# A change to a kernel

A Trainium2 kernel in Tile for eight cores. Each change is traced through the code before it is run; then its result is given, and at the end why.

## The reference

~~~python
import math
import jax, jax.numpy as jnp
from jax import lax
import numpy as np
D_MODEL = 1024
BATCH = 1
SEQ = 1024
DEPTH = 2
N_MIXERS = 2
EXPAND = 2
E = EXPAND * D_MODEL
A_HEADS = 4
A_DH = E // A_HEADS
A_CONV = 4
QKV_BLOCK = 4
CHUNK = 64
B_CONV = 3
PLE_DIM = 256
N_A = (DEPTH + 1) // 2
N_B = DEPTH // 2
ALPHA = (2.0 * DEPTH) ** 0.25
BETA = (8.0 * DEPTH) ** -0.25
LN_EPS = 1e-5
GN_EPS = 1e-6
kernel_name = "hybrid_mlstm_shortconv_deepnorm"
def _layer_norm(x, g, b):
    xf = x.astype(jnp.float32)
    mu = jnp.mean(xf, axis=-1, keepdims=True)
    var = jnp.mean(jnp.square(xf - mu), axis=-1, keepdims=True)
    y = (xf - mu) * lax.rsqrt(var + LN_EPS) * g.astype(jnp.float32) + b.astype(jnp.float32)
    return y.astype(x.dtype)
def _causal_dwconv(u, w):
    K = w.shape[0]
    return lax.conv_general_dilated(
        u, w[:, None, :].astype(u.dtype), window_strides=(1,), padding=[(K - 1, 0)],
        dimension_numbers=("NWC", "WIO", "NWC"), feature_group_count=u.shape[-1])
def _blockdiag(u, w):
    g, blk, _ = w.shape
    ub = u.reshape(u.shape[:-1] + (g, blk))
    return jnp.einsum("bsgi,gio->bsgo", ub, w.astype(u.dtype)).reshape(u.shape)
def _mlstm_cell(q, k, v, i_pre, f_pre):
    Bsz, S, _ = q.shape
    nc = S // CHUNK
    def heads(t):
        return t.astype(jnp.float32).reshape(Bsz, nc, CHUNK, A_HEADS, A_DH).transpose(1, 0, 3, 2, 4)
    def gates(t):
        return t.astype(jnp.float32).reshape(Bsz, nc, CHUNK, A_HEADS).transpose(1, 0, 3, 2)
    qh = heads(q)
    kh = heads(k) * (A_DH ** -0.5)
    vh = heads(v)
    ig = gates(i_pre)
    lf = jax.nn.log_sigmoid(gates(f_pre))
    causal = jnp.tril(jnp.ones((CHUNK, CHUNK), dtype=bool))
    def body(carry, xs):
        C, n, m = carry
        qc, kc, vc, igc, lfc = xs
        a = jnp.cumsum(lfc, axis=-1)
        Dm = a[..., :, None] - a[..., None, :] + igc[..., None, :]
        Dm = jnp.where(causal, Dm, -jnp.inf)
        g = a + m[..., None]
        mj = jnp.maximum(g, jnp.max(Dm, axis=-1))
        sc = jnp.einsum("bhjd,bhsd->bhjs", qc, kc) * jnp.exp(Dm - mj[..., None])
        inter = jnp.exp(g - mj)
        num = jnp.einsum("bhjs,bhsd->bhjd", sc, vc) \
            + inter[..., None] * jnp.einsum("bhjk,bhvk->bhjv", qc, C)
        den = jnp.sum(sc, axis=-1) + inter * jnp.einsum("bhjk,bhk->bhj", qc, n)
        h = num / jnp.maximum(jnp.abs(den), jnp.exp(-mj))[..., None]
        aL = a[..., -1]
        ws = aL[..., None] - a + igc
        m_new = jnp.maximum(aL + m, jnp.max(ws, axis=-1))
        decay = jnp.exp(ws - m_new[..., None])
        carry_scale = jnp.exp(aL + m - m_new)
        C_new = carry_scale[..., None, None] * C + jnp.einsum("bhsv,bhsk->bhvk", vc * decay[..., None], kc)
        n_new = carry_scale[..., None] * n + jnp.einsum("bhs,bhsk->bhk", decay, kc)
        return (C_new, n_new, m_new), h
    init = (jnp.zeros((Bsz, A_HEADS, A_DH, A_DH), jnp.float32),
            jnp.zeros((Bsz, A_HEADS, A_DH), jnp.float32),
            jnp.zeros((Bsz, A_HEADS), jnp.float32))
    _, hs = lax.scan(body, init, (qh, kh, vh, ig, lf))
    return hs.transpose(1, 0, 3, 2, 4).reshape(Bsz, S, A_HEADS, A_DH)
def _mlstm_branch(x, w_in, conv_w, conv_b, w_q, w_k, w_v, b_i, b_f, gn_w, skip, w_out):
    Bsz, S, _ = x.shape
    proj = x @ w_in.astype(x.dtype)
    xm, o_pre, z, gts = jnp.split(proj, [E, 2 * E, 3 * E], axis=-1)
    i_pre = gts[..., :A_HEADS] + b_i.astype(x.dtype)
    f_pre = gts[..., A_HEADS:] + b_f.astype(x.dtype)
    xc = jax.nn.silu(_causal_dwconv(xm, conv_w) + conv_b.astype(x.dtype))
    q = _blockdiag(xc, w_q)
    k = _blockdiag(xc, w_k)
    v = _blockdiag(xm, w_v)
    h = _mlstm_cell(q, k, v, i_pre, f_pre)
    mu = jnp.mean(h, axis=-1, keepdims=True)
    var = jnp.mean(jnp.square(h - mu), axis=-1, keepdims=True)
    hn = ((h - mu) * lax.rsqrt(var + GN_EPS)).reshape(Bsz, S, E) * gn_w.astype(jnp.float32)
    y = (jax.nn.sigmoid(o_pre.astype(jnp.float32)) * hn
         + skip.astype(jnp.float32) * xc.astype(jnp.float32)) * jax.nn.silu(z.astype(jnp.float32))
    return y.astype(x.dtype) @ w_out.astype(x.dtype)
def _shortconv_branch(x, w_in, conv_w, w_out):
    proj = x @ w_in.astype(x.dtype)
    bg, cg, hx, z = jnp.split(proj, 4, axis=-1)
    u = _causal_dwconv(cg * hx, conv_w)
    y = jax.nn.silu(z) * bg * u
    return y @ w_out.astype(x.dtype)
def setup_float32(seed: int = 0) -> dict:
    key = jax.random.key(0)
    ks = jax.random.split(key, 24)
    nrm = jax.random.normal
    f32 = jnp.float32
    return {
        "x": nrm(ks[0], (BATCH, SEQ, D_MODEL), f32),
        "p": nrm(ks[1], (DEPTH, BATCH, SEQ, PLE_DIM), f32),
        "a_w_in": nrm(ks[2], (N_A, D_MODEL, 3 * E + 2 * A_HEADS), f32) * D_MODEL ** -0.5,
        "a_conv_w": nrm(ks[3], (N_A, A_CONV, E), f32) * A_CONV ** -0.5,
        "a_conv_b": 0.01 * nrm(ks[4], (N_A, E), f32),
        "a_w_q": nrm(ks[5], (N_A, E // QKV_BLOCK, QKV_BLOCK, QKV_BLOCK), f32) * QKV_BLOCK ** -0.5,
        "a_w_k": nrm(ks[6], (N_A, E // QKV_BLOCK, QKV_BLOCK, QKV_BLOCK), f32) * QKV_BLOCK ** -0.5,
        "a_w_v": nrm(ks[7], (N_A, E // QKV_BLOCK, QKV_BLOCK, QKV_BLOCK), f32) * QKV_BLOCK ** -0.5,
        "a_b_i": 0.1 * nrm(ks[8], (N_A, A_HEADS), f32),
        "a_b_f": jnp.linspace(3.0, 6.0, A_HEADS, dtype=f32)[None, :] + 0.1 * nrm(ks[9], (N_A, A_HEADS), f32),
        "a_gn_w": 1.0 + 0.02 * nrm(ks[10], (N_A, E), f32),
        "a_skip": 1.0 + 0.02 * nrm(ks[11], (N_A, E), f32),
        "a_w_out": nrm(ks[12], (N_A, E, D_MODEL), f32) * (E ** -0.5) * BETA,
        "b_w_in": nrm(ks[13], (N_B, D_MODEL, 4 * E), f32) * D_MODEL ** -0.5,
        "b_conv_w": nrm(ks[14], (N_B, B_CONV, E), f32) * B_CONV ** -0.5,
        "b_w_out": nrm(ks[15], (N_B, E, D_MODEL), f32) * (E ** -0.5) * BETA,
        "ln_g": 1.0 + 0.02 * nrm(ks[16], (DEPTH, D_MODEL), f32),
        "ln_b": 0.02 * nrm(ks[17], (DEPTH, D_MODEL), f32),
        "ple_w": nrm(ks[18], (DEPTH, PLE_DIM, D_MODEL), f32) * PLE_DIM ** -0.5,
        "ple_gate_w": nrm(ks[19], (DEPTH, D_MODEL, D_MODEL), f32) * D_MODEL ** -0.5,
    }
def reference_float32(x, p, a_w_in, a_conv_w, a_conv_b, a_w_q, a_w_k, a_w_v, a_b_i, a_b_f, a_gn_w,
              a_skip, a_w_out, b_w_in, b_conv_w, b_w_out, ln_g, ln_b, ple_w, ple_gate_w):
    for i in range(DEPTH):
        j = i // N_MIXERS
        if i % N_MIXERS == 0:
            y = _mlstm_branch(x, a_w_in[j], a_conv_w[j], a_conv_b[j], a_w_q[j], a_w_k[j], a_w_v[j],
                              a_b_i[j], a_b_f[j], a_gn_w[j], a_skip[j], a_w_out[j])
        else:
            y = _shortconv_branch(x, b_w_in[j], b_conv_w[j], b_w_out[j])
        x = _layer_norm(ALPHA * x + y, ln_g[i], ln_b[i])
        gate = jax.nn.sigmoid(x @ ple_gate_w[i].astype(x.dtype))
        x = x + gate * (p[i].astype(x.dtype) @ ple_w[i].astype(x.dtype))
    return x
_drawn_inputs = setup_float32
def setup_float32(seed=0):
    import zlib
    import numpy as np
    out = dict(_drawn_inputs(seed))
    spreads = {}
    factors = {'a_conv_b': 8.0, 'a_b_i': 64.0, 'a_gn_w': 47.093, 'a_skip': 43.168}
    for name, (base, spread) in spreads.items():
        noise = np.random.default_rng([zlib.crc32(name.encode()), seed]).standard_normal(out[name].shape)
        drawn = base * np.exp(spread * noise) if base else spread * noise
        out[name] = __import__('jax').numpy.asarray(drawn.astype(out[name].dtype))
    for name, factor in factors.items():
        out[name] = (out[name] * factor).astype(out[name].dtype)
    return out
def setup_inputs():
    return {k: jnp.asarray(v).astype(jnp.bfloat16) for k, v in setup_float32(0).items()}
def reference(**inputs):
    out = reference_float32(**{k: v.astype(jnp.float32) for k, v in inputs.items()})
    return jax.tree.map(lambda v: v.astype(jnp.bfloat16), out)
~~~

## The kernel

This version passes the check below. Parts that the changes do not touch are left out, as marked.

~~~python
import contextlib
from concourse import bass, mybir
from concourse.kernels.custom_comms.operand import DstId, remote_transfer
from concourse.libnrt import (
    PhysicalAddress,
    get_dma_mask_from_physical,
    logical_to_physical_core_id,
)
from concourse.masks import make_identity
BF = mybir.dt.bfloat16
F32 = mybir.dt.float32
ALU = mybir.AluOpType
ACT = mybir.ActivationFunctionType
ALPHA = 4.0 ** 0.25
LN_EPS = 1e-5
GN_EPS = 1e-6
PAD = 4
def input_shard_spec():
    return {}
def kernel(tc, ins, outs):
    nc = tc.nc
    SP = nc.sync
    P = 128
    x_in, p_in = ins["x"][0], ins["p"]
    a_w = ins["a_w_in"][0].rearrange("(k p) n -> p k n", p=P)
    b_w = ins["b_w_in"][0].rearrange("(k p) n -> p k n", p=P)
    out = outs[0]
    spid = nc.sync.partition_id()
    vpid = nc.vector.partition_id()
    vpar = vpid % 2
    with contextlib.ExitStack() as st:
        W = st.enter_context(tc.tile_pool(name="W", bufs=1, side="left"))
        PS = st.enter_context(tc.tile_pool(name="PS", bufs=8, space=bass.MemoryType.PSUM))
        def bank(name):
            return PS.tile([P, 512], F32, name=name, tag="bank")
        def bank16(name):
            return PS.tile([P, 1024], BF, name=name, tag="bank")
        st.enter_context(tc.manual_schedule())
        vpid2 = (vpid // 2) * 2 + 1 - vpid % 2
        V_, S_, G_ = nc.vector, nc.scalar, nc.gpsimd
        mm = nc.tensor.matmul
        yall = W.tile([P, 2, 4, 4, 64], BF, name="yall")
        halo = W.tile([P, 12, 64], BF, name="halo")
        XO = 2 * (PAD + 1024)
        rx = W.tile([P, XO + 2048 + 4096], BF, name="rx")
        xm_o = rx[:, 0:XO].rearrange("p (c t) -> p c t", c=2)
        xc_o = rx[:, XO : XO + 2048].rearrange("p (c t) -> p c t", c=2)
        xT1 = rx[:, XO + 2048 : XO + 6144].rearrange("p (b k t) -> p b k t", b=8, k=8)
        ident = W.tile([P, P], BF, name="ident")
        identf = W.tile([P, P], F32, name="identf")
        rows = W.tile([P, P], BF, name="rows")
        rows2 = W.tile([P, P], BF, name="rows2")
        pen2 = W.tile([P, 2, 64], F32, name="pen2")
        vec2 = W.tile([P, P], F32, name="vec2")
        vall = W.tile([P, 7, 16], F32, name="vall")
        wsel = W.tile([P, 3, 4, 4], BF, name="wsel")
        wraw = W.tile([P, 3, 4, 4], BF, name="wraw")
        gb = W.tile([P, 2], BF, name="gb")
        pn = W.tile([P, 2, 256], BF, name="pn")
        epst = W.tile([P, 1], F32, name="epst")
        onesf = W.tile([P, P], F32, name="onesf")
        ones = W.tile([P, P], BF, name="ones")
        o512 = W.tile([P, P], BF, name="o512")
        o1024 = W.tile([P, P], BF, name="o1024")
        tri = W.tile([P, P], F32, name="tri")
        bdm = W.tile([P, 32, 4], BF, name="bdm")
        vecs = W.tile([P, 7, 4], F32, name="vecs")
        gnh = W.tile([P, 4], F32, name="gnh")
        lng2 = W.tile([P, 2, 8, 64], BF, name="lng2")
        lnb2 = W.tile([P, 2, 8, 64], BF, name="lnb2")
        xoT = W.tile([P, 8, P], BF, name="xoT")
        pTt = W.tile([P, 2, 2, P], BF, name="pTt")
        pleA = W.tile([P, 8, P], BF, name="pleA")
        pleB = W.tile([P, 8, P], BF, name="pleB")
        w_pl = W.tile([P, 2, 2, 1024], BF, name="w_pl")
        w_outA = W.tile([P, 16, 1024], BF, name="w_outA", tag="wo", bufs=1)
        w_gA = W.tile([P, 8, 1024], BF, name="w_gA", tag="wg", bufs=1)
        stX = contextlib.ExitStack()
        stL = contextlib.ExitStack()
        stE = contextlib.ExitStack()
        E = stE.enter_context(tc.tile_pool(name="E", bufs=1, side="right"))
        xT = E.tile([P, 8, 512], BF, name="xT")
        xown = E.tile([P, 8, 64], BF, name="xown")
        xTo = E.tile([P, 8, 8, 64], BF, name="xTo")
        w_xm = E.tile([P, 8, 256], BF, name="w_xm")
        w_g = E.tile([P, 8, 2], BF, name="w_g")
        w_o = E.tile([P, 8, 512], BF, name="w_o")
        w_z = E.tile([P, 8, 512], BF, name="w_z")
        Xp = stX.enter_context(tc.tile_pool(name="Xp", bufs=1, side="right"))
        xn = Xp.tile([P, 4, 1024], BF, name="xn")
        xn1 = Xp.tile([64, 1024], BF, name="xn1")
        nc.vector.memset(rows[:], 0.0)
        spid2 = (spid // 2) * 2 + 1 - spid % 2
        sh = spid // 2
        xr = x_in.rearrange("(b p) d -> p b d", p=P)
        for b in range(2):
            SP.dma_start(out=xn[:, b, :], in_=xr[:, b, :])
        SP.dma_start(out=xn1[:], in_=x_in[bass.ds(spid * 64 + 512, 64), :])
        SP.dma_start(out=xn[:, 2:4, :], in_=xr[:, 2:4, :])
        SP.dma_start(out=w_xm[:], in_=a_w[:, :, bass.ds(spid * 256, 256)])
        flatv = lambda nm: ins[nm].rearrange("u (c p) -> (u c) p", p=P)
        SP.dma_start(out=rows[0:64, :], in_=ins["a_conv_w"][0].rearrange("t (c p) -> (t c) p", p=P))
        SP.dma_start(out=rows[64:80, :], in_=flatv("a_conv_b"))
        SP.dma_start(out=rows[80:96, :], in_=flatv("a_gn_w"))
        SP.dma_start(out=rows[96:112, :], in_=flatv("a_skip"))
        SP.dma_start(out=w_g[:, :, 0:1], in_=a_w[:, :, bass.ds(sh + 6144, 1)])
        SP.dma_start(out=w_g[:, :, 1:2], in_=a_w[:, :, bass.ds(sh + 6148, 1)])
        AQ = nc.gpsimd
        gpid = nc.gpsimd.partition_id()
        gpar = gpid % 2
        V_.memset(ones[:], 1.0)
        pw = bank("warm")
        def warm_pe(n):
            for i in range(n):
                mm(pw[:, 0:P], lhsT=ones[:], rhs=ones[:], start=True, stop=True)
        warm_pe(20)
        make_identity(nc, ident[:])
        cc = st.enter_context(tc.collective(
            replica_groups=[list(range(8))], shared_outs=[rx[:], yall[:], halo[:]], sems=14))
        s_x, s_xm, s_xc, s_y0, s_y1, s_h, *s_f = cc.sems
        for j, nm in ((0, "a_w_q"), (1, "a_w_k"), (2, "a_w_v")):
            src = ins[nm][0].rearrange("(c g) i o -> (g i) c o", g=32)
            AQ.dma_start(out=wraw[:, j], in_=src[:, bass.ds((gpid // 2) * 4, 4), :])
        AQ.dma_start(out=gb[:, 0:1], in_=ins["a_b_i"][0, bass.ds(gpid // 2, 1)].partition_broadcast(P))
        AQ.dma_start(out=gb[:, 1:2], in_=ins["a_b_f"][0, bass.ds(gpid // 2, 1)].partition_broadcast(P))
        def transposes(b):
            pt = bank16("pt")
            for k in range(8):
                nc.tensor.transpose(pt[:, k * P : (k + 1) * P], xn[:, b, k * P : (k + 1) * P], ident[:])
            dst = xT[:, :, b * P : (b + 1) * P]
            src = pt[:].rearrange("p (k t) -> p k t", k=8)
            if b % 2:
                S_.copy(dst, src)
            else:
                V_.tensor_copy(dst, src)
        transposes(0)
        transposes(1)
        pt = bank16("pt1")
        for k in range(8):
            nc.tensor.transpose(pt[:, k * 64 : (k + 1) * 64], xn1[:, k * P : (k + 1) * P], ident[0:64, 0:64])
        V_.tensor_copy(xown[:], pt[:, 0:512].rearrange("p (k t) -> p k t", k=8))
        inc_x = cc.remote_dma_broadcast_einops(rx[:, XO + 2048 : XO + 6144].rearrange("p (b f) -> p b f", b=8),
                                               xown[:].rearrange("p k t -> p (k t)"),
                                               remote_sem=s_x, repeat="R p f -> S p R f")
        G_.memset(w_z[0:1, 0, 0:1], 0.0)
        for w_t, base in ((w_z, 4096), (w_o, 2048)):
            SP.dma_start(out=w_t[:, :, 0:256], in_=a_w[:, :, bass.ds(spid * 256 + base, 256)])
            SP.dma_start(out=w_t[:, :, 256:512], in_=a_w[:, :, bass.ds(spid2 * 256 + base, 256)])
        V_.memset(bdm[:], 1.0)
        V_.memset(epst[:], LN_EPS)
        V_.memset(onesf[:], 1.0)
        V_.memset(o512[:], 1.0 / 512)
        V_.memset(o1024[:], 1.0 / 1024)
        V_.memset(halo[:, 8:12, :], 0.0)
        V_.memset(rows2[:], 0.0)
        V_.memset(pen2[:], 0.0)
        G_.affine_select(out=tri[:], in_=onesf[:], pattern=[[1, P]], compare_op=ALU.is_ge,
                         fill=0.0, base=0, channel_multiplier=-1)
        make_identity(nc, identf[:])
        G_.affine_select(out=bdm[:], in_=bdm[:], pattern=[[-4, 32], [0, 4]], compare_op=ALU.is_ge,
                         fill=0.0, base=0, channel_multiplier=1)
        G_.affine_select(out=bdm[:], in_=bdm[:], pattern=[[4, 32], [0, 4]], compare_op=ALU.is_ge,
                         fill=0.0, base=3, channel_multiplier=-1)
        G_.affine_select(out=pen2[:], in_=pen2[:], pattern=[[64, 2], [1, 64]], compare_op=ALU.is_ge,
                         fill=1e30, base=0, channel_multiplier=-1)
        gblk = (2 * (gpid % 4) + gpid // 4, 8 + 2 * (gpid % 4) + 1 - gpid // 4)
        for v in range(2):
            AQ.dma_start(out=pn[64 * v : 64 * v + 64],
                         in_=p_in[:, 0, bass.ds(gblk[v] * 64, 64), :].rearrange("l t d -> t l d"))
        AQ.dma_start(out=rows2[0:16, :], in_=flatv("ln_g"))
        AQ.dma_start(out=rows2[16:32, :], in_=flatv("ln_b"))
# ... lines 172 to 174 left out
        wob = ins["b_w_out"][0].rearrange("(k p) n -> p k n", p=P)
        SP.dma_start(out=w_pl[:], in_=ins["ple_w"].rearrange("l (k p) n -> p l k n", p=P))
        L = stL.enter_context(tc.tile_pool(name="L1", bufs=1, side="left"))
        xm = L.tile([P, 2, PAD + 1024], BF, name="xm")
        xc = L.tile([P, 2, 1024], BF, name="xc")
        V_.memset(xm[:, :, 0:PAD], 0.0)
        def proj_xm(th, cs=range(2)):
            for c in cs:
                pp = bank("pxm")
                for k in range(8):
                    mm(pp[:], lhsT=w_xm[:, k, c * P : (c + 1) * P], rhs=x_th(th, k),
                       start=k == 0, stop=k == 7)
                S_.copy(xm[:, c, PAD + th * 512 : PAD + (th + 1) * 512], pp[:])
        par_view = lambda t: t.rearrange("p k (m u r) -> p k m u r", u=2, r=64)
        x_th = lambda th, k: xT1[:, :, k, :] if th else xT[:, k, :]
        def own_x(th):
            src = xT1.rearrange("p (m u) k r -> p k m u r", u=2) if th else par_view(xT[:])
            G_.tensor_copy(xTo[:, :, 4 * th : 4 * th + 4, :], src[:, :, :, bass.ds(gpar, 1), :])
        warm_pe(8)
        for b in range(2, 4):
            transposes(b)
        warm_pe(14)
        proj_xm(0)
        own_x(0)
        pt = bank16("ptv")
        nc.tensor.transpose(pt[:, 0:P], rows[:], ident[:])
        V_.tensor_copy(vall[:].rearrange("p a c -> p (a c)"), pt[:, 0:112])
        V_.tensor_copy(vecs[:, :, 0:2], vall[:, :, bass.ds(vpid * 2, 2)])
        V_.tensor_copy(vecs[:, :, 2:4], vall[:, :, bass.ds(vpid2 * 2, 2)])
        cw = lambda c, t: vecs[:, t, c : c + 1]
        cb = lambda c: vecs[:, 4, c : c + 1]
        skp = lambda c: vecs[:, 6, c : c + 1]
        bcw = lambda t, c: vec2[:, 32 + 16 * t + c : 33 + 16 * t + c]
        def conv(th, c):
            tag, nb = ("f32a", 2) if th == 0 else (("f32b", 1), ("f32c", 1))[c]
            acc = L.tile([P, 512], F32, name="acc", tag=tag, bufs=nb)
            for t in (3, 2, 1, 0):
                o = PAD - 3 + t + th * 512
                if t == 3:
                    V_.tensor_scalar_mul(acc[:], xm[:, c, o : o + 512], cw(c, t))
                else:
                    V_.scalar_tensor_tensor(out=acc[:], in0=xm[:, c, o : o + 512], scalar=cw(c, t),
                                            in1=acc[:], op0=ALU.mult, op1=ALU.add)
            return acc
        def silu_xc(th, c, acc):
            S_.activation(xc[:, c, th * 512 : (th + 1) * 512], acc[:], ACT.Silu, bias=cb(c))
        stX.close()
        L = stL.enter_context(tc.tile_pool(name="L", bufs=1, side="left", reuse_waits="tile"))
        cc.wait_inc(s_x, inc_x, acquire=[rx[:, XO + 2048 : XO + 6144]])
        own_x(1)
        wqT = L.tile([P, 4, P], BF, name="wqT")
        wkT = L.tile([P, 4, P], BF, name="wkT")
        wvB = L.tile([P, 4, P], BF, name="wvB")
        Mq = L.tile([P, 4, P], BF, name="Mq")
        G_.tensor_copy(wsel[:, :, 0:2, :], wraw[:, :, bass.ds(gpar * 2, 2), :])
        G_.tensor_copy(wsel[:, :, 2:4, :], wraw[:, :, bass.ds(2 - gpar * 2, 2), :])
        bds = [wvB] + [L.tile([P, 4, P], BF, name="bd", bufs=2) for _ in range(2)]
        for j, bd in ((2, wvB), (0, bds[1]), (1, bds[2])):
            for c in range(4):
                G_.tensor_tensor(out=bd[:, c, :].rearrange("p (g o) -> p g o", o=4), in0=bdm[:],
                                 in1=wsel[:, j, c : c + 1, :].to_broadcast([P, 32, 4]), op=ALU.mult)
        a00 = conv(0, 0)
        proj_xm(1, (0,))
        pg = bank("pg")
        for b in range(4):
            for k in range(8):
                mm(pg[:, 2 * b : 2 * b + 2], lhsT=xT[:, k, b * P : (b + 1) * P], rhs=w_g[:, k, :],
                   start=k == 0, stop=k == 7)
        for b in range(8):
            for k in range(8):
                o = 64 * (b % 2)
                mm(pg[o : o + 64, 8 + 2 * (b // 2) : 10 + 2 * (b // 2)], lhsT=xT1[:, b, k, :], rhs=w_g[:, k, :],
                   start=k == 0, stop=k == 7)
        gbf = L.tile([P, 2], F32, name="gbf")
        V_.tensor_copy(gbf[:], gb[:])
        pgv = pg[:, 0:16].rearrange("p (b q) -> p q b", q=2)
        ig = L.tile([P, 8], F32, name="ig")
        fg = L.tile([P, 8], F32, name="fg")
        V_.tensor_scalar_add(ig[:], pgv[:, 0, :], gbf[:, 0:1])
        V_.tensor_scalar_add(fg[:], pgv[:, 1, :], gbf[:, 1:2])
        na = L.tile([P, 8], F32, name="na")
        V_.scalar_tensor_tensor(out=na[:], in0=fg[:], scalar=-1.0, in1=fg[:], op0=ALU.mult, op1=ALU.min)
        ex = L.tile([P, 8], F32, name="ex")
        S_.activation(ex[:], na[:], ACT.Exp)
        proj_xm(1, (1,))
        ln = L.tile([P, 8], F32, name="ln")
        S_.activation(ln[:], ex[:], ACT.Ln, bias=1.0)
        G = L.tile([P, 4, 512], BF, name="G")
        X = L.tile([P, 4, 512], BF, name="X")
        zs = L.tile([P, 4, 512], BF, name="zs", tag="bfa", bufs=1)
        def proj_own(w_t, c):
            pp = bank("poz")
            for k in range(8):
                mm(pp[:], lhsT=w_t[:, k, c * P : (c + 1) * P],
                   rhs=xTo[:, k, :, :].rearrange("p m r -> p (m r)"), start=k == 0, stop=k == 7)
            return pp
        def proj_z(c):
            S_.activation(zs[:, c, :], proj_own(w_z, c)[:], ACT.Silu)
        tos = {}
        def proj_o(c):
            tos[c] = L.tile([P, 512], BF, name="to", bufs=2)
            S_.activation(tos[c][:], proj_own(w_o, c)[:], ACT.Tanh, scale=0.5)
        def make_g(c):
            to = tos[c]
            V_.scalar_tensor_tensor(out=G[:, c, :], in0=to[:], scalar=1.0, in1=zs[:, c, :],
                                    op0=ALU.add, op1=ALU.mult)
            V_.tensor_scalar_mul(G[:, c, :], G[:, c, :], gnh[:, c : c + 1])
        xms = lambda c: (xm[:] if c < 2 else xm_o)[:, c % 2, :]
        xcs = lambda c: (xc[:] if c < 2 else xc_o)[:, c % 2, :]
        V = L.tile([P, 8, 512], BF, name="V")
        vsum = L.tile([P, 8], F32, name="vsum")
        vmean = L.tile([P, 8], F32, name="vmean")
        def make_v(s):
            pp = bank("pv")
            for c in range(4):
                mm(pp[:, c * P : (c + 1) * P], lhsT=xms(c)[:, PAD + s * P : PAD + (s + 1) * P],
                   rhs=wvB[:, c, :], start=True, stop=True)
            S_.activation(V[:, s, :], pp[:], ACT.Copy, accum_out=vsum[:, s : s + 1])
            V_.tensor_scalar_mul(vmean[:, s : s + 1], vsum[:, s : s + 1], 1.0 / 512)
            V_.tensor_scalar(out=V[:, s, :], in0=V[:, s, :], scalar1=vmean[:, s : s + 1], scalar2=None,
                             op0=ALU.subtract)
        silu_xc(0, 0, a00)
        silu_xc(0, 1, conv(0, 1))
        V_.memset(w_gA[0:1, 0, 0:1], 0.0)
        SP.dma_start(out=w_gA[:, 0:4, :], in_=gwa[0][:, 0:4, :])
        SP.dma_start(out=w_outA[:, 0:2, :], in_=woa[:, 0:2, :])
        proj_z(0)
        proj_z(1)
        silu_xc(1, 0, conv(1, 0))
        lf = L.tile([P, 8], F32, name="lf")
        V_.scalar_tensor_tensor(out=lf[:], in0=fg[:], scalar=0.0, in1=ln[:], op0=ALU.min, op1=ALU.subtract)
        lfp = L.tile([P, 8], F32, name="lfp")
        V_.memset(lfp[:], 0.0)
        V_.tensor_tensor_scan(out=lfp[:, 1:8], data0=onesf[:, 0:7], data1=lf[:, 0:7], initial=0.0,
                              op0=ALU.mult, op1=ALU.add)
        proj_z(2)
        silu_xc(1, 1, conv(1, 1))
        def swap_send(src, dst, sem):
            for arm in tc.SwitchCoreId([mybir.EngineType.Pool], n=256):
                lg = arm.logical % 8
                base = arm.logical - lg
                peer = logical_to_physical_core_id(base + (lg ^ 1), arm.node_id_4, trn_type="TRN2")
                pa = PhysicalAddress.from_phys(peer)
                mask = get_dma_mask_from_physical(arm.pa.phys, peer)
                cc.remote_dma_fused([remote_transfer(
                    dst_ids=[DstId(rid=pa.rid, pnc=pa.pnc)], dma_engine_mask=mask, remote_sem=sem.sem,
                    src=src[:], dst=dst[:])])
        def swap_wait(dst, sem):
            for arm in tc.SwitchCoreId([mybir.EngineType.Pool], n=256):
                lg = arm.logical % 8
                peer = logical_to_physical_core_id(arm.logical - lg + (lg ^ 1), arm.node_id_4, trn_type="TRN2")
                mask = get_dma_mask_from_physical(arm.pa.phys, peer)
                cc.wait_inc(sem, bin(mask).count("1"), acquire=[dst[:]])
        swap_send(xm, xm_o, s_xm)
        swap_wait(xm_o, s_xm)
        G_.tensor_copy(xoT[:, :, 0:64], xT[:, :, bass.ds(gblk[0] * 64, 64)])
        G_.tensor_copy(xoT[:, :, 64:128], xT1[:, bass.ds(gblk[1] - 8, 1), :, :].rearrange("p b k t -> p (b k) t"))
        swap_send(xc, xc_o, s_xc)
        G_.memset(w_gA[0:1, 4, 0:1], 0.0)
        SP.dma_start(out=w_gA[:, 4:8, :], in_=gwa[0][:, 4:8, :])
        for k0, k1 in ((2, 4), (4, 8), (8, 12), (12, 16)):
            G_.memset(w_outA[0:1, k0, 0:1], 0.0)
            SP.dma_start(out=w_outA[:, k0:k1, :], in_=woa[:, k0:k1, :])
        swap_wait(xc_o, s_xc)
        for bd, dstT in zip(bds[1:], (wqT, wkT)):
            pt = bank16("ptw")
            for c in range(4):
                nc.tensor.transpose(pt[:, c * P : (c + 1) * P], bd[:, c, :], ident[:])
            S_.copy(dstT[:], pt[:, 0:512].rearrange("p (c t) -> p c t", c=4))
        pA = bank("pA")
        mm(pA[:, 0:8], lhsT=tri[:], rhs=lf[:], start=True, stop=False)
        mm(pA[:, 0:8], lhsT=onesf[:], rhs=lfp[:], start=False, stop=True)
        Ac = L.tile([P, 8], F32, name="Ac")
        V_.tensor_copy(Ac[:], pA[:, 0:8])
        bg_ = L.tile([P, 8], F32, name="bgate")
        V_.tensor_sub(bg_[:], ig[:], Ac[:])
        V_.tensor_scalar_mul(gnh[:], vecs[:, 5, :], 0.5)
        for s in range(4):
            make_v(s)
        proj_z(3)
        pT = bank("pTg")
        nc.tensor.transpose(pT[0:8, 0:P], bg_[:], identf[:])
        nc.tensor.transpose(pT[0:8, P : 2 * P], Ac[:], identf[:])
        bT = L.tile([8, 2, P], F32, name="bT")
        V_.tensor_copy(bT[:], pT[0:8, 0 : 2 * P].rearrange("p (q t) -> p q t", q=2))
        cm = L.tile([8, P], F32, name="cm")
        V_.tensor_tensor_scan(out=cm[:], data0=bT[:, 0, :], data1=bT[:, 0, :], initial=0.0,
                              op0=ALU.max, op1=ALU.max)
        for s in range(4, 8):
            make_v(s)
        xco = L.tile([P, 4, 8, 64], BF, name="xco", tag="bfb", bufs=1)
        V_.tensor_copy(xco[:, 0:2], par_view(xc[:])[:, :, :, bass.ds(vpar, 1), :])
        proj_o(0)
        pq = bank("pq")
        nc.tensor.transpose(pq[0:1, 0:8], cm[:, P - 1 : P], identf[0:8, 0:8])
        bm = L.tile([1, 8], F32, name="bm")
        V_.tensor_copy(bm[:], pq[0:1, 0:8])
        pmx = L.tile([1, 8], F32, name="pmx")
        V_.memset(pmx[:], 0.0)
        V_.tensor_tensor_scan(out=pmx[:, 1:8], data0=bm[:, 0:7], data1=bm[:, 0:7], initial=0.0,
                              op0=ALU.max, op1=ALU.max)
        wexp = L.tile([P, 1], F32, name="wexp")
        S_.activation(wexp[:], epst[:], ACT.Exp)
        make_g(0)
        pm = bank("pm")
        for c in range(4):
            mm(pm[:, c * P : (c + 1) * P], lhsT=wqT[:, c, :], rhs=wkT[:, c, :], start=True, stop=True)
        V_.tensor_scalar_mul(Mq[:].rearrange("p c t -> p (c t)"), pm[:], 512.0 ** -0.5)
        V_.tensor_copy(xco[:, 2:4], par_view(xc_o)[:, :, :, bass.ds(vpar, 1), :])
        xcf = xco[:].rearrange("p c m r -> p c (m r)")
        for c in range(4):
            G_.tensor_scalar(out=X[:, c, :], in0=xcf[:, c, :], scalar1=skp(c), scalar2=None, op0=ALU.mult)
            G_.tensor_tensor(out=X[:, c, :], in0=X[:, c, :], in1=zs[:, c, :], op=ALU.mult)
        proj_o(1)
        pq2 = bank("pq2")
        nc.tensor.transpose(pq2[0:8, 0:1], pmx[:], identf[0:1, 0:1])
        pmT = L.tile([8, 1], F32, name="pmT")
        V_.tensor_copy(pmT[:], pq2[0:8, 0:1])
        Mr = L.tile([8, 3, P], BF, name="Mr")
        mf = L.tile([8, P], F32, name="mf")
# ... lines 395 to 398 left out
        MMo = L.tile([8, 3, 64], BF, name="MMo")
        V_.tensor_copy(MMo[:], Mr[:].rearrange("p q (u r) -> p q u r", u=2)[:, :, bass.ds(vpar, 1), :])
        make_g(1)
        proj_o(2)
        Mb = L.tile([P, 8, 64], F32, name="Mb")
        Mbm = L.tile([P, 8, 64], F32, name="Mbm", tag="f32b", bufs=1)
        encm = L.tile([P, 8, 64], F32, name="encm", tag="f32c", bufs=1)
        for hb in range(2):
            pb = bank("pb")
            for m in range(4):
                sl_ = ident[0:8, 4 * hb + m : 4 * hb + m + 1].to_broadcast([8, P])
                mm(pb[:, m * P : (m + 1) * P], lhsT=sl_, rhs=MMo[:, 0:2, :].rearrange("p q r -> p (q r)"),
                   start=True, stop=False, skip_group_check=True)
                mm(pb[:, m * P + 64 : (m + 1) * P], lhsT=sl_, rhs=MMo[:, 2, :], start=False, stop=True,
                   skip_group_check=True)
            pbv = pb[:].rearrange("p (m q r) -> p m q r", m=4, q=2)
            sl = slice(4 * hb, 4 * hb + 4)
            V_.tensor_copy(Mb[:, sl, :], pbv[:, :, 0, :])
            S_.activation(encm[:, sl, :], pbv[:, :, 1, :], ACT.Exp, scale=-1.0)
        qp = L.tile([P, 4, 512], BF, name="qp")
        V_.tensor_tensor(out=Mbm[:], in0=Mb[:], in1=pen2[:, bass.ds(vpar, 1), :].to_broadcast([P, 8, 64]), op=ALU.add)
        spans = [[], []]
        tot = [0, 0]
# ... lines 422 to 426 left out
        Dh = [L.tile([P, tot[hf]], BF, name=f"D{hf}") for hf in range(2)]
        def decay(hf, blocks=range(8)):
            for i, (o, n) in enumerate(spans[hf]):
                if i not in blocks:
                    continue
                m0 = max(i, 4 * hf)
                bia = bg_[:, i : i + 1]
                if i >= 4 * hf:
                    S_.activation(Dh[hf][:, o : o + 64], Mbm[:, i, :], ACT.Exp, bias=bia, scale=-1.0)
                    o, n, m0 = o + 64, n - 64, m0 + 1
                if n:
                    S_.activation(Dh[hf][:, o : o + n], Mb[:, m0 : m0 + n // 64, :].rearrange("p m r -> p (m r)"),
                                  ACT.Exp, bias=bia, scale=-1.0)
        for c in range(4):
            pp = bank("pqp")
            mm(pp[:], lhsT=Mq[:, c, :], rhs=xcf[:, c, :], start=True, stop=True)
            if c % 2:
                V_.tensor_copy(qp[:, c, :], pp[:])
# ... lines 445 to 450 left out
        C = st.enter_context(tc.tile_pool(name="C", bufs=1, side="right", reuse_waits="tile"))
# ... lines 452 to 459 left out
        def load_chunk(i, pool, tag, bufs, gate=False):
            key = order[i]
            t = pool.tile([P, 8, 512], BF, name="ch", tag=tag, bufs=bufs)
            if gate:
                G_.memset(t[0:1, 0, 0:1], 0.0)
            c0 = col0[key[0]] + key[1] * 512
            SP.dma_start(out=t[:], in_=b_w[:, :, c0 : c0 + 512])
            chunks[key] = t
        for i in range(3):
            load_chunk(i, C, "ch", NC1)
        decay(1, range(4))
        warm = L.tile([P, 2], F32, name="warm")
        y = L.tile([P, 8, 4, 64], BF, name="y", tag="bfb", bufs=1)
        ev = encm[:].rearrange("p m r -> p (m r)")
        def scores(hf, blocks=None):
            for i, (o, n) in enumerate(spans[hf]):
                if blocks is not None and i not in blocks:
                    continue
                pp = bank("psc")
                t0 = max(i, 4 * hf) * 64
                for c in range(4):
                    mm(pp[:, 0:n], lhsT=xcs(c)[:, i * P : (i + 1) * P], rhs=qp[:, c, t0 : t0 + n],
                       start=c == 0, stop=c == 3)
                V_.tensor_mul(Dh[hf][:, o : o + n], pp[:, 0:n], Dh[hf][:, o : o + n])
        def av(hf, pp, c0, lhs, first):
            for i, (o, n) in enumerate(spans[hf]):
                mm(pp[:, c0 + 256 - n : c0 + 256], lhsT=lhs(i), rhs=Dh[hf][:, o : o + n],
                   start=first and i == 0, stop=i == len(spans[hf]) - 1, skip_group_check=True)
        def denominator(hf):
            pden = bank("pden")
            av(hf, pden, 0, lambda i: ones[:], True)
            dd = L.tile([P, 256], F32, name="dd", tag="f32a", bufs=2)
            dde = L.tile([P, 256], F32, name="dde", bufs=2)
            V_.scalar_tensor_tensor(out=dd[:], in0=pden[:, 0:256], scalar=-1.0, in1=ev[:, 256 * hf : 256 * hf + 256],
                                    op0=ALU.mult, op1=ALU.max)
            V_.tensor_tensor(out=dd[:], in0=pden[:, 0:256], in1=dd[:], op=ALU.max)
            V_.scalar_tensor_tensor(out=dde[:], in0=dd[:], scalar=GN_EPS, in1=dd[:], op0=ALU.mult, op1=ALU.mult)
            return dde
        def numerator(hf):
            sq = L.tile([P, 4, 256], BF, name="sq", tag="bfa", bufs=1)
            t2 = L.tile([P, 4, 256], BF, name="t2", bufs=2)
            hs = slice(256 * hf, 256 * hf + 256)
            for c2 in range(2):
                pp = bank("pnum")
                for c in range(2):
                    av(hf, pp, 256 * c, lambda i: V[:, i, (2 * c2 + c) * P : (2 * c2 + c + 1) * P], c == 0)
                pv = pp[:].rearrange("p (c t) -> p c t", c=2)
                S_.activation(sq[:, 2 * c2 : 2 * c2 + 2, :], pv, ACT.Square)
                V_.tensor_mul(t2[:, 2 * c2 : 2 * c2 + 2, :], pv, G[:, 2 * c2 : 2 * c2 + 2, hs])
            return sq, t2
        def variance(hf, sq, dde):
            pvar = bank("pvar")
            for c in range(4):
                mm(pvar[:, 0:256], lhsT=o512[:], rhs=sq[:, c, :], start=c == 0, stop=c == 3)
            rs = L.tile([P, 256], F32, name="rs", tag="f32a", bufs=2)
            V_.tensor_add(rs[:], pvar[:, 0:256], dde[:])
            rsb = L.tile([P, 256], BF, name="rsb", bufs=2)
            S_.activation(rsb[:], rs[:], ACT.Abs_reciprocal_sqrt)
            return rsb
        def finish_y(hf, t2, rsb):
            V_.tensor_mul(t2[:], t2[:], rsb[:].unsqueeze(1).to_broadcast([P, 4, 256]))
            yv = y[:, 4 * hf : 4 * hf + 4, :, :].rearrange("p m c r -> p c m r")
            for c2, q0 in ((0, vpar * 2), (1, 2 - vpar * 2)):
                cs = slice(2 * c2, 2 * c2 + 2)
                V_.tensor_add(yv[:, bass.ds(q0, 2)], t2[:, cs, :].rearrange("p c (m r) -> p c m r", r=64),
                              X[:, cs, 256 * hf : 256 * hf + 256].rearrange("p c (m r) -> p c m r", r=64))
        def own_dest(par, m):
            return m if par == 0 else (m + 4) % 8
        def phys_of(arm, r):
            return logical_to_physical_core_id(arm.logical - arm.logical % 8 + r, arm.node_id_4, trn_type="TRN2")
        def send_y(f, sem):
            for arm in tc.SwitchCoreId([mybir.EngineType.Pool], n=256):
                lg = arm.logical % 8
                for m in range(4 * f, 4 * f + 4):
                    peer = phys_of(arm, own_dest(lg % 2, m))
                    pa = PhysicalAddress.from_phys(peer)
                    cc.remote_dma_fused([remote_transfer(
                        dst_ids=[DstId(rid=pa.rid, pnc=pa.pnc)],
                        dma_engine_mask=get_dma_mask_from_physical(arm.pa.phys, peer), remote_sem=sem.sem,
                        src=y[:, m], dst=yall[:, f, lg // 2])])
        def recv_y(f, sem):
            for arm in tc.SwitchCoreId([mybir.EngineType.Pool], n=256):
                lg = arm.logical % 8
                par = (lg // 4 + f) % 2
                n = sum(bin(get_dma_mask_from_physical(phys_of(arm, r), arm.pa.phys)).count("1")
                        for r in range(par, 8, 2))
                cc.wait_inc(sem, n, acquire=[yall[:, f]])
        scores(0)
        make_g(3)
# ... lines 549 to 562 left out
        pt = bank16("ptp")
# ... lines 564 to 572 left out
        def embed(l, dst):
            for hb in range(2):
                pp = bank("pple")
                for d in range(4):
                    for k in range(2):
                        mm(pp[:, d * P : (d + 1) * P], lhsT=w_pl[:, l, k, (4 * hb + d) * P : (4 * hb + d + 1) * P],
                           rhs=pTt[:, l, k, :], start=k == 0, stop=k == 1)
                S_.mul(dst[:, 4 * hb : 4 * hb + 4, :].rearrange("p d t -> p (d t)"), pp[:], 0.5)
# ... lines 581 to 583 left out
        T = st.enter_context(tc.tile_pool(name="T", bufs=1, side="left", reuse_waits="tile"))
# ... lines 585 to 588 left out
        def late_chunks(i0, i1):
            for i in range(i0, i1):
                load_chunk(i, *((C, "ch", NC1) if i < 14 else (T, "ch2", NC2)))
        def flat(t):
            return t.rearrange("p d t -> p (d t)")
        hv = lambda t, u: t[:, :, 64 * u : 64 * u + 64]
        def out_proj(w_t, rhs, pacc, kts, dmajor=()):
            for kt, d in [(kt, d) for kt in kts for d in range(8)] + [(kt, d) for d in range(8) for kt in dmajor]:
                mm(pacc[d // 6][:, d % 6 * 64 : d % 6 * 64 + 64], lhsT=w_t[:, kt, d * P : (d + 1) * P], rhs=rhs(kt),
                   start=kt == 0 and d % 6 == 0, stop=kt == 15, skip_group_check=True)
        def out_a(u, *a):
            out_proj(w_outA, lambda kt: yall[:, u, kt // 4, kt % 4, :], *a)
        class Norm:
            def __init__(self, l, u, pacc, xres, dst):
                self.l, self.u, self.dst = l, u, dst
                self.r = T.tile([P, 8, 64], BF, name="ln_r", bufs=2)
                self.s2 = T.tile([P, 8, 64], BF, name="ln_s", bufs=2)
                for h, sl in enumerate((slice(0, 6), slice(6, 8))):
                    V_.scalar_tensor_tensor(out=self.r[:, sl], in0=hv(xres, u)[:, sl], scalar=ALPHA,
                                            in1=pacc[h][:, 0 : (384, 128)[h]].rearrange("p (d t) -> p d t", t=64),
                                            op0=ALU.mult, op1=ALU.add)
                    S_.activation(self.s2[:, sl], self.r[:, sl], ACT.Square)
            def stats(self):
                self.pst = [bank("pst"), bank("pst")]
                for pst, src in zip(self.pst, (self.r, self.s2)):
                    for d in range(8):
                        mm(pst[:, 0:64], lhsT=o1024[:], rhs=src[:, d, :], start=d == 0, stop=d == 7)
            def apply(self):
                nm = T.tile([P, 64], BF, name="ln_m", bufs=2)
                mq = T.tile([P, 64], F32, name="ln_q", bufs=2)
                rr = T.tile([P, 64], BF, name="ln_rr", bufs=2)
                t = T.tile([P, 8, 64], BF, name="ln_t", bufs=2)
# ... lines 621 to 633 left out
                V_.tensor_add(dst[:, b], t[:, b], lnb2[:, l, b])
        def gate(u, w_t, x1, ks=range(8), pp=None, ds=range(8)):
            pp = pp or [bank("pgt"), bank("pgt")]
            for k in ks:
                for d in ds:
                    mm(pp[d // 4][:, d % 4 * 64 : d % 4 * 64 + 64], lhsT=w_t[:, k, d * P : (d + 1) * P],
                       rhs=hv(x1, u)[:, k, :], start=k == 0 and d % 4 == 0, stop=k == 7, skip_group_check=True)
            return pp
        halves = (range(0, 4), range(4, 8))
        def with_ple(u, x1, ple):
            xp = T.tile([P, 8, 64], BF, name="xp", bufs=2)
            V_.tensor_add(xp[:], hv(ple, u), hv(x1, u))
            return xp
        def gated(u, pp, xp, ple, dst):
            th_ = T.tile([P, 8, 64], BF, name="th", bufs=2)
            for h in range(2):
                sl = slice(4 * h, 4 * h + 4)
                S_.activation(flat(th_[:, sl]), pp[h][:, 0:256], ACT.Tanh, scale=0.5)
                V_.tensor_mul(th_[:, sl], th_[:, sl], hv(ple, u)[:, sl])
                V_.tensor_add(dst[:, sl], th_[:, sl], xp[:, sl])
        x1 = T.tile([P, 8, P], BF, name="x1")
        x2 = T.tile([P, 8, P], BF, name="x2")
# ... lines 656 to 664 left out
        w_outB = W.tile([P, 16, 1024], BF, name="w_outB", tag="wo", bufs=1)
        def load_out_b(q):
            SP.dma_start(out=w_outB[:, 4 * q : 4 * q + 4, :], in_=wob[:, 4 * q : 4 * q + 4, :])
# ... lines 668 to 679 left out
        def chunk_mm(key, pp, t0, t1):
            ch = chunks[key]
            for d in range(4):
                for k in range(8):
                    mm(pp[:, d * P + t0 : d * P + t1], lhsT=ch[:, k, d * P : (d + 1) * P],
                       rhs=x2[:, k, t0:t1], start=k == 0, stop=k == 7)
        g = T.tile([P, 16, 2, 66], BF, name="g")
        u_ = T.tile([P, 16, 2, 64], BF, name="u_")
# ... lines 688 to 691 left out
        w_gB = W.tile([P, 8, 1024], BF, name="w_gB", tag="wg", bufs=1)
        gated(1, pg1, xp1, pleA, hv(x2, 1))
        def conv_b(gi):
            uf = T.tile([P, 4, 2, 62], F32, name="uf", bufs=2)
            for d in range(4):
                c = 4 * gi + d
                V_.tensor_scalar_mul(uf[:, d], g[:, c, :, 4:66], bcw(2, c))
                V_.scalar_tensor_tensor(out=uf[:, d], in0=g[:, c, :, 3:65], scalar=bcw(1, c), in1=uf[:, d],
                                        op0=ALU.mult, op1=ALU.add)
                V_.scalar_tensor_tensor(out=u_[:, c, :, 2:], in0=g[:, c, :, 2:64], scalar=bcw(0, c), in1=uf[:, d],
                                        op0=ALU.mult, op1=ALU.add)
        for gi in range(4):
# ... lines 704 to 711 left out
            cgs = T.tile([P, 4, P], BF, name="cgs", bufs=2)
# ... lines 713 to 719 left out
            if gi == 3:
                gl = T.tile([P, 2, 16, 2], BF, name="gl")
                V_.tensor_copy(gl[:].rearrange("p v c t -> p c v t"), g[:, :, :, 64:66])
                inc = cc.remote_dma_broadcast_einops(halo[:, 0:8, :], gl[:].rearrange("p v c t -> p (v c t)"),
                                                     remote_sem=s_h, repeat="R p f -> S p R f")
                cc.wait_inc(s_h, inc, acquire=[halo[:]])
                late_chunks(13, 16)
                for k0, k1 in ((8, 12), (12, 14), (14, 16)):
# ... lines 728 to 733 left out
        bz = T.tile([P, 16, P], BF, name="bz")
        bzv = bz[:].rearrange("p c (v t) -> p c v t", v=2)
        for gi in range(4):
            pz, pbg = bank("pb_z"), bank("pb_b")
            chunk_mm(("z", gi), pz, 0, P)
            zsb = T.tile([P, 4, P], BF, name="zsb", bufs=2)
# ... lines 740 to 749 left out
            if gi == 2:
# ... lines 751 to 754 left out
                ue = T.tile([P, 16, 2, 2], F32, name="ue")
                ut = T.tile([P, 16, 2, 2], F32, name="ut")
# ... lines 757 to 763 left out
        warm2 = T.tile([P, 1], F32, name="warm2")
        S_.activation(warm2[:], epst[:], ACT.Abs_reciprocal_sqrt)
        def out_b(u, *a):
            out_proj(w_outB, lambda kt: bz[:, kt, 64 * u : 64 * u + 64], *a)
        x3 = T.tile([P, 8, P], BF, name="x3")
        fin = rx[:, 0:8192].rearrange("p (h s d) -> p h s d", h=2, s=8)
        ov = out[0].rearrange("(v s p) d -> v p s d", v=2, p=64)
        def out_t(u, pp, xp):
            oT = T.tile([P, 8, 64], BF, name="oT", bufs=2)
            gated(u, pp, xp, pleB, oT[:])
            return oT
        def back(oT, hb):
            px = bank16("px")
            for d in range(4):
                nc.tensor.transpose(px[0:64, d * P : (d + 1) * P], oT[:, 4 * hb + d, :], ident[:])
            return px
        def send_out(u, hb, px):
# ... lines 781 to 783 left out
            for arm in tc.SwitchCoreId([mybir.EngineType.Pool], n=256):
# ... lines 785 to 793 left out
                else:
                    for far in range(2):
                        n = sum(bin(get_dma_mask_from_physical(phys_of(arm, r), root)).count("1")
                                for r in range(max(1, 4 * far), 4 * far + 4))
                        cc.wait_inc(sems[far], n, acquire=[fin[us, hb, 4 * far : 4 * far + 4, :]])
        pac1, pac0 = [[bank("pbc"), bank("pbc")] for _ in range(2)]
        out_b(1, pac1, range(16))
# ... lines 801 to 831 left out
~~~

## The check

Each version is built for the chip and then run in the instruction-level simulator with its race detector on. The run must end, and the outputs must be finite and agree with the reference within bounds. A version can fail by a data race, a semaphore race, a deadlock, NaN or inf, wrong values, a read of memory that it has not written, or a refusal by the build. The simulator fills memory that was never written with NaN and refuses most reads of bytes that still belong to an earlier tile. Tile gives a tile its slot at its first write; tiles of one tag take their slots in the order in which the code first writes them, while other ready work may be reordered; a deadlock over slots is found when the kernel is built.

## Change 1, to the kernel above

~~~diff
--- before.py
+++ after.py
@@ -42,10 +42,13 @@
         yall = W.tile([P, 2, 4, 4, 64], BF, name="yall")
         halo = W.tile([P, 12, 64], BF, name="halo")
         XO = 2 * (PAD + 1024)
-        rx = W.tile([P, XO + 2048 + 4096], BF, name="rx")
+        XF = 512 + 16
+        rx = W.tile([P, XO + 2048 + 8 * XF], BF, name="rx")
         xm_o = rx[:, 0:XO].rearrange("p (c t) -> p c t", c=2)
         xc_o = rx[:, XO : XO + 2048].rearrange("p (c t) -> p c t", c=2)
-        xT1 = rx[:, XO + 2048 : XO + 6144].rearrange("p (b k t) -> p b k t", b=8, k=8)
+        rx_x = rx[:, XO + 2048 : XO + 2048 + 8 * XF]
+        xT1 = rx_x.rearrange("p (b f) -> p b f", b=8)[:, :, 0:512].rearrange("p b (k t) -> p b k t", k=8)
+        g_x = rx_x.rearrange("p (b f) -> p b f", b=8)[:, :, 512:528]
         ident = W.tile([P, P], BF, name="ident")
         identf = W.tile([P, P], F32, name="identf")
         rows = W.tile([P, P], BF, name="rows")
@@ -80,7 +83,8 @@
         stE = contextlib.ExitStack()
         E = stE.enter_context(tc.tile_pool(name="E", bufs=1, side="right"))
         xT = E.tile([P, 8, 512], BF, name="xT")
-        xown = E.tile([P, 8, 64], BF, name="xown")
+        xown = E.tile([P, XF], BF, name="xown")
+        w_g8 = E.tile([P, 8, 8], BF, name="w_g8")
         xTo = E.tile([P, 8, 8, 64], BF, name="xTo")
         w_xm = E.tile([P, 8, 256], BF, name="w_xm")
         w_g = E.tile([P, 8, 2], BF, name="w_g")
@@ -91,10 +95,10 @@
         xn1 = Xp.tile([64, 1024], BF, name="xn1")
         nc.vector.memset(rows[:], 0.0)
         spid2 = (spid // 2) * 2 + 1 - spid % 2
-        sh = spid // 2
         xr = x_in.rearrange("(b p) d -> p b d", p=P)
         for b in range(2):
             SP.dma_start(out=xn[:, b, :], in_=xr[:, b, :])
+        SP.dma_start(out=w_g8[:], in_=a_w[:, :, 6144:6152])
         SP.dma_start(out=xn1[:], in_=x_in[bass.ds(spid * 64 + 512, 64), :])
         SP.dma_start(out=xn[:, 2:4, :], in_=xr[:, 2:4, :])
         SP.dma_start(out=w_xm[:], in_=a_w[:, :, bass.ds(spid * 256, 256)])
@@ -103,8 +107,6 @@
         SP.dma_start(out=rows[64:80, :], in_=flatv("a_conv_b"))
         SP.dma_start(out=rows[80:96, :], in_=flatv("a_gn_w"))
         SP.dma_start(out=rows[96:112, :], in_=flatv("a_skip"))
-        SP.dma_start(out=w_g[:, :, 0:1], in_=a_w[:, :, bass.ds(sh + 6144, 1)])
-        SP.dma_start(out=w_g[:, :, 1:2], in_=a_w[:, :, bass.ds(sh + 6148, 1)])
         AQ = nc.gpsimd
         gpid = nc.gpsimd.partition_id()
         gpar = gpid % 2
@@ -138,9 +140,15 @@
         pt = bank16("pt1")
         for k in range(8):
             nc.tensor.transpose(pt[:, k * 64 : (k + 1) * 64], xn1[:, k * P : (k + 1) * P], ident[0:64, 0:64])
-        V_.tensor_copy(xown[:], pt[:, 0:512].rearrange("p (k t) -> p k t", k=8))
-        inc_x = cc.remote_dma_broadcast_einops(rx[:, XO + 2048 : XO + 6144].rearrange("p (b f) -> p b f", b=8),
-                                               xown[:].rearrange("p k t -> p (k t)"),
+        xo = xown[:, 0:512].rearrange("p (k t) -> p k t", k=8)
+        V_.tensor_copy(xo, pt[:, 0:512].rearrange("p (k t) -> p k t", k=8))
+        pt = bank("pgo")
+        for h in range(2):
+            for k in range(8):
+                mm(pt[64 * h : 64 * h + 64, 0:8], lhsT=xo[:, k, :], rhs=w_g8[:, k, :], start=k == 0, stop=k == 7)
+        V_.tensor_copy(xown[:, 512:520], pt[:, 0:8])
+        V_.tensor_sub(xown[:, 520:528], pt[:, 0:8], xown[:, 512:520])
+        inc_x = cc.remote_dma_broadcast_einops(rx_x.rearrange("p (b f) -> p b f", b=8), xown[:],
                                                remote_sem=s_x, repeat="R p f -> S p R f")
         G_.memset(w_z[0:1, 0, 0:1], 0.0)
         for w_t, base in ((w_z, 4096), (w_o, 2048)):
@@ -190,11 +198,11 @@
         def own_x(th):
             src = xT1.rearrange("p (m u) k r -> p k m u r", u=2) if th else par_view(xT[:])
             G_.tensor_copy(xTo[:, :, 4 * th : 4 * th + 4, :], src[:, :, :, bass.ds(gpar, 1), :])
-        warm_pe(8)
         for b in range(2, 4):
             transposes(b)
         warm_pe(14)
         proj_xm(0)
+        G_.tensor_copy(w_g[:], w_g8[:].rearrange("p k (q h) -> p k q h", h=4)[:, :, :, bass.ds(gpid // 2, 1)].rearrange("p k q h -> p k (q h)"))
         own_x(0)
         pt = bank16("ptv")
         nc.tensor.transpose(pt[:, 0:P], rows[:], ident[:])
@@ -220,7 +228,7 @@
             S_.activation(xc[:, c, th * 512 : (th + 1) * 512], acc[:], ACT.Silu, bias=cb(c))
         stX.close()
         L = stL.enter_context(tc.tile_pool(name="L", bufs=1, side="left", reuse_waits="tile"))
-        cc.wait_inc(s_x, inc_x, acquire=[rx[:, XO + 2048 : XO + 6144]])
+        cc.wait_inc(s_x, inc_x, acquire=[rx_x])
         own_x(1)
         wqT = L.tile([P, 4, P], BF, name="wqT")
         wkT = L.tile([P, 4, P], BF, name="wkT")
@@ -240,18 +248,18 @@
             for k in range(8):
                 mm(pg[:, 2 * b : 2 * b + 2], lhsT=xT[:, k, b * P : (b + 1) * P], rhs=w_g[:, k, :],
                    start=k == 0, stop=k == 7)
-        for b in range(8):
-            for k in range(8):
-                o = 64 * (b % 2)
-                mm(pg[o : o + 64, 8 + 2 * (b // 2) : 10 + 2 * (b // 2)], lhsT=xT1[:, b, k, :], rhs=w_g[:, k, :],
-                   start=k == 0, stop=k == 7)
         gbf = L.tile([P, 2], F32, name="gbf")
         V_.tensor_copy(gbf[:], gb[:])
-        pgv = pg[:, 0:16].rearrange("p (b q) -> p q b", q=2)
+        pgv = pg[:, 0:8].rearrange("p (b q) -> p q b", q=2)
+        gxv = g_x.rearrange("p (m u) (j q h) -> p u j q h m", u=2, j=2, h=4)
         ig = L.tile([P, 8], F32, name="ig")
         fg = L.tile([P, 8], F32, name="fg")
-        V_.tensor_scalar_add(ig[:], pgv[:, 0, :], gbf[:, 0:1])
-        V_.tensor_scalar_add(fg[:], pgv[:, 1, :], gbf[:, 1:2])
+        for q, t in enumerate((ig, fg)):
+            V_.tensor_scalar_add(t[:, 0:4], pgv[:, q, :], gbf[:, q : q + 1])
+            for o in range(2):
+                hs = slice(64 * o, 64 * o + 64)
+                hi, lo = [gxv[hs, o, j, q, bass.ds(vpid // 2, 1), :].rearrange("p h m -> p (h m)") for j in range(2)]
+                V_.scalar_tensor_tensor(out=t[hs, 4:8], in0=lo, scalar=gbf[hs, q : q + 1], in1=hi, op0=ALU.add, op1=ALU.add)
         na = L.tile([P, 8], F32, name="na")
         V_.scalar_tensor_tensor(out=na[:], in0=fg[:], scalar=-1.0, in1=fg[:], op0=ALU.mult, op1=ALU.min)
         ex = L.tile([P, 8], F32, name="ex")
~~~

### Trace

1. Hunks in order.
 - `XF = 512 + 16`: `rx` grows. New views are `rx_x`, `xT1` (block pitch 528) and `g_x` (the last 16 of each block).
 - `xown` becomes `[P, 528]`, and `w_g8` `[P, 8, 8]` is added in pool `E`.
 - `sh` is removed, and one DMA of columns 6144:6152 into `w_g8` is added.
 - The two `w_g` DMAs are removed.
 - A new bank `pgo` is written by 16 matmuls. Two Vector writes fill `xown[:, 512:528]`, and the broadcast now carries 528 columns.
 - `warm_pe(8)` is removed, and a Pool copy from `w_g8` to `w_g` is added.
 - The wait on `s_x` acquires `rx_x`.
 - The second-half gate matmuls in `pg` are removed. `ig` and `fg` columns 4:8 now come from `g_x`.

2. Layout of `rx`. `XO` is 2·1028 = 2056, so `rx_x` starts at 4104 and ends at 4104 + 8·528 = 8328, which is the new tile width. `xm_o` (0:2056) and `xc_o` (2056:4104) do not move. Block 0 holds x in 4104:4616 and gates in 4616:4632. Block 7 holds x in 7800:8312 and gates in 8312:8328. `fin = rx[:, 0:8192]` still fits. Could `fin` land on bytes still to be read? The only new readers of the tail are the early `ig`/`fg` instructions, well ahead of the final sends, and the halo exchange stands between the two. Part of `send_out` is left out, but its printed waits keep their form.

3. Readers of `xT1` under pitch 528. `x_th(1, k)` gives `[P, 8, 64]` with steps 528 and 1, so 512 columns in token order. `own_x(1)` splits b into (m u), giving steps 1056 and 528, with no merge. The `xoT` copy takes one block and merges `(b k)`: b has size 1, k has step 64. A pitch of 528 against 8·64 = 512 would matter only if b took a second value. It takes one, so the addresses are block base + 64k + t. That is the correct block, `gblk[1] - 8`.

4. Source of the gates. `w_g8` is loaded by SP from `a_w[:, :, 6144:6152]`: columns 0..3 are the input gates of the four heads and 4..7 the forget gates, agreeing with the removed offsets 6144 + sh and 6148 + sh. The runs are 16 bytes, which is slow but legal. Who writes `w_g` now? The Pool copy with `"p k (q h) -> p k q h", h=4` at head `gpid // 2` selects columns h and 4 + h, an output of `[P, 8, 2]`. It stands after `proj_xm(0)`, and the first reader, the `pg` loop, stands later. The dependency is tracked through the tile `w_g`. Both operands are in SBUF, so Pool may run it.

5. Matmuls into `pgo`. For h = 0, k = 0..7 writes `pt[0:64, 0:8]`. For h = 1 it writes `pt[64:128, 0:8]`. `lhsT` is `xo[:, k, :]` `[128, 64]` and `rhs` is `w_g8[:, k, :]` `[128, 8]`, both bf16, with fp32 output. Does the start of h = 1 clear h = 0? The Trainium skill's PSUM page says a first matmul clears bits in its bank only over the 32-partition quadrants it writes. M = 64 at partition 64 covers quadrants 2 and 3, while h = 0 used 0 and 1, and its group is already finished. Nothing is lost. Row t and row 64 + t both hold the gates of own token t.

6. Bank slots, tag "bank", 8 bufs. The first writes are warm, pt(0), pt(1), pt1, pgo, pt(2), pt(3), pxm(c=0), pxm(c=1). The ninth is pxm(c=1), where before the ninth was `ptv`. Could it wait on `pw` while `pw` waits on something later? The last use of `pw` is `warm_pe(14)`, which stands before `proj_xm(0)`, and the pt tiles are emptied by Vector or Scalar copies written earlier still. No cycle forms. `pgo` is released by the subtraction, which needs only the copy before it.

7. The two Vector writes. `xown[:, 512:520]` takes the bf16 rounding of `pt[:, 0:8]`. `V_.tensor_sub(xown[:, 520:528], pt[:, 0:8], xown[:, 512:520])` has one PSUM input and one SBUF input, within the limit of one PSUM tensor input. It reads what the previous Vector instruction wrote; the Trainium skill's Vector page warns that such a read can be stale without a semaphore. Does one exist? Both instructions name the tile `xown`, and Tile emits the semaphores from read-after-write on tile ranges, so the pair is ordered. The output is bf16 in SBUF, not PSUM, and no accumulation is involved.

8. Broadcast. The source `xown[:]` has all 528 columns written: 0:512 by the copy, 512:520, then 520:528. The destination `[P, 8, 528]` puts rank b in block b, the same einops string as before with f = 528. Must f be a power of two? The halo send uses 64 and the Trainium skill states no such limit; 1056 bytes per row is above 512 and its pitch is a multiple of 32. `inc_x` is taken from the call itself, so the wait target follows any change of count. Only this broadcast raises `s_x`.

9. The read of `g_x`. `acquire=[rx_x]` covers columns 4104:8328, gates included, and stands before the `ig` code. `gxv` splits b = 2m + u and the 16 as 8j + 4q + h. Trip q=0, o=0: partitions 0:64, u=0, `hi` at j=0, offsets 4616 + 1056m + head. Trip q=1, o=1: partitions 64:128, u=1, offsets 4616 + 528 + 1056m + 4 + head for hi, 8 more for lo. The last, m = 3, lands in block 7. The removed loop put block b on partitions 64·(b % 2) in column 4 + b // 2; the new one puts block 2m + o on partitions 64o in column 4 + m. The mapping agrees.

10. The `(h m)` merge and the Pool `(q h)` merge. h has size 1 in both, with step 1 beside m at step 1056, or beside q at step 4. Does the merged dimension exist as a single step? It does: 4 elements at 1056, and 2 at step 4, since the unit dimension adds no address. A strict stride test that ignored size 1 would refuse it, as it would the `xoT` merge of step 3; no printed line shows one. This stays the main doubt.

11. Operands of `scalar_tensor_tensor`. `lo`, `hi`, `gbf[hs, ...]` and `t[hs, 4:8]` all start at partition 0 or at 64, so both SBUF inputs share a quadrant and the hang rule on differing quadrants is not met. The value is lo + bias + hi in fp32 internally, and hi plus lo keeps about 16 significand bits, enough for the cumulative gates. Together with `t[:, 0:4]` from `pgv` (now `pg[:, 0:8]`, all written) every column of `ig` and `fg` has a writer before `na`.

12. Leftovers. `sh` has no other printed reader. The new loop names `t`, `q`, `o`, `hs` shadow nothing captured, because the lambdas and `conv` bind their own t. Space grows by 256 bytes in `rx`, 32 in `xown` and 128 for `w_g8`; the total cannot be formed, as `NC1` and parts of the `C` and `T` setup are left out. Queue order: Pool's send waits for Vector, then PE, then the `w_g8` DMA, which SP issues before any DMA gated on Pool's `w_z` memset. No loop arises.

13. Weighing. Values, ordering, banks and semaphore count all close. The riskiest new access is the Vector read of `g_x`, closed by `acquire=[rx_x]` and by the send of the whole `xown[:]`. The remaining risk is a build refusal, over a unit-dimension merge or over space. The forecast is that the version passes.

Verdict before the run: it passes the check (chance of passing: 83 in 100).

### Result

The version passed the check.

## Why change 1 passed

A near version produced NaN or inf:

~~~text
concourse.bass_interp.WorkerFailure: Worker process crashed during simulation: 1 (exit code 1), 6 (exit code 1), 8 (exit code 1)
Worker 1 raised bass_rust.NonfiniteError: xown_142 has 6 nan elements, 0.00887784090909091%
(The other workers' errors are in this exception's `raised`, and on stderr.)
~~~

From that version to this one:

~~~diff
--- before.py
+++ after.py
@@ -49,5 +49,5 @@
         rx_x = rx[:, XO + 2048 : XO + 2048 + 8 * XF]
         xT1 = rx_x.rearrange("p (b f) -> p b f", b=8)[:, :, 0:512].rearrange("p b (k t) -> p b k t", k=8)
-        g_x = rx_x.bitcast(F32).rearrange("p (b f) -> p b f", b=8)[:, :, 256:264]
+        g_x = rx_x.rearrange("p (b f) -> p b f", b=8)[:, :, 512:528]
         ident = W.tile([P, P], BF, name="ident")
         identf = W.tile([P, P], F32, name="identf")
@@ -147,5 +147,6 @@
             for k in range(8):
                 mm(pt[64 * h : 64 * h + 64, 0:8], lhsT=xo[:, k, :], rhs=w_g8[:, k, :], start=k == 0, stop=k == 7)
-        V_.tensor_copy(xown[:].bitcast(F32)[:, 256:264], pt[:, 0:8])
+        V_.tensor_copy(xown[:, 512:520], pt[:, 0:8])
+        V_.tensor_sub(xown[:, 520:528], pt[:, 0:8], xown[:, 512:520])
         inc_x = cc.remote_dma_broadcast_einops(rx_x.rearrange("p (b f) -> p b f", b=8), xown[:],
                                                remote_sem=s_x, repeat="R p f -> S p R f")
@@ -251,5 +252,5 @@
         V_.tensor_copy(gbf[:], gb[:])
         pgv = pg[:, 0:8].rearrange("p (b q) -> p q b", q=2)
-        gxv = g_x.rearrange("p (m u) (q h) -> p u q h m", u=2, h=4)
+        gxv = g_x.rearrange("p (m u) (j q h) -> p u j q h m", u=2, j=2, h=4)
         ig = L.tile([P, 8], F32, name="ig")
         fg = L.tile([P, 8], F32, name="fg")
@@ -258,6 +259,6 @@
             for o in range(2):
                 hs = slice(64 * o, 64 * o + 64)
-                V_.tensor_scalar_add(t[hs, 4:8], gxv[hs, o, q, bass.ds(vpid // 2, 1), :].rearrange("p h m -> p (h m)"),
-                                     gbf[hs, q : q + 1])
+                hi, lo = [gxv[hs, o, j, q, bass.ds(vpid // 2, 1), :].rearrange("p h m -> p (h m)") for j in range(2)]
+                V_.scalar_tensor_tensor(out=t[hs, 4:8], in0=lo, scalar=gbf[hs, q : q + 1], in1=hi, op0=ALU.add, op1=ALU.add)
         na = L.tile([P, 8], F32, name="na")
         V_.scalar_tensor_tensor(out=na[:], in0=fg[:], scalar=-1.0, in1=fg[:], op0=ALU.mult, op1=ALU.min)
~~~

The place most likely to break is the payload: fp32 gate values must travel in the bf16 tile `xown`. `V_.tensor_copy(xown[:, 512:520], pt[:, 0:8])` stores the rounded value, and `V_.tensor_sub(xown[:, 520:528], pt[:, 0:8], xown[:, 512:520])` stores the remainder. Both are real finite bf16 numbers, and the receiver adds them with the bias in one `scalar_tensor_tensor`.

The near version wrote raw fp32 through `xown[:].bitcast(F32)[:, 256:264]`. Read as bf16, the low half of such a word is arbitrary bits, and an exponent field of all ones with a nonzero mantissa is NaN. The message agrees: 128 × 528 = 67584 elements, and 6 / 67584 = 0.0088778 %. `pgo` holds each gate in rows t and 64 + t, so an even count, likely 3 low halves twice, fits. Workers 1, 6 and 8 are listed as crashed, which is compatible with data-dependent bits; only worker 1's error is printed, so the list does not show which other cores held NaN.

The deciding rule comes from the message: the simulator refuses NaN seen when the tile is read in its own dtype, here bf16. Likely it was met as the broadcast read `xown[:]`; the message does not name the instruction. On a chip a plain copy would likely carry those bytes unchanged (not run).

The trace in hindsight. The forecast was right. Step 7 traced the lines that differ from the near version, and steps 8 and 9 hold as well: both halves are written from PSUM, all 528 columns are filled before the send, and `acquire=[rx_x]` holds the reads. Recounted: 4104 + 8·528 = 8328, gates of block 0 at 4616, step 1056 between m, and growth of 256, 32 and 128 bytes all hold. The pass settles step 10's doubt over the `(h m)` and `(q h)` merges, and the space that step 12 could not total because `NC1` and the pool setup are left out. Step 2's closing on `fin` leaned partly on unseen `send_out` lines. Step 11 weighed the hi/lo split only for precision; that it also keeps every element a finite bf16 went unsaid.

To carry over. When fp32 values are packed into a bf16 tile that is sent to other cores, check whether each 16-bit element is itself a finite bf16 number: a bitcast can make NaN patterns that the simulator refuses, while a rounded part plus its remainder stays finite for finite gates of ordinary size.
